# Transformer layer with attention, convolution and a Strassen-form gated feed-forward

A Trainium2 kernel in Tile, and a series of changes to it. Each change is traced through the code, then its result is given.

The kernel computes one layer with attention and a gated convolution path, a mixing product with a layer norm, and a feed-forward part whose products use seven block products (`p1` to `p7`) per tile. Each float32 operand is split into a high and a low F32R part, and `three` sums three matmuls in PSUM. In the feed-forward part the generator `left` makes operands of the products into `self.W`; `refill` advances it while `held` plus the next cost stays within `RING = 9`, the buffer count of tag `w`. `up(g)` consumes the first kind of operand against the sets `self.X` and stores to DRAM gated results, among them `self.VM` for the samples, and weight sums in `self.TW`; `down(g)` multiplies the results by `w_down` and finishes with a norm. The framework records every access to a tile or DRAM tensor in program order and places the semaphores, so what the code must get right is that order, the slot counts and the start flags of the matmul groups.

## The inputs

The reference program's inputs, by name, type and shape:

~~~text
x_prompt: float32 [1, 2048, 1024]
x_sample: float32 [1, 32, 1024]
cache_k: float32 [1, 1, 2048, 8, 64]
cache_v: float32 [1, 1, 2048, 8, 64]
cache_logf: float32 [1, 1, 2048, 8]
state_mix_conv: float32 [1, 1, 2, 512]
state_ffn_conv: float32 [1, 1, 2, 2816]
w_in: float32 [1, 1024, 3080]
b_f: float32 [1, 8]
conv_w: float32 [1, 3, 512]
conv_b: float32 [1, 512]
w_out: float32 [1, 1024, 1024]
ln1_g: float32 [1, 1024]
ln1_b: float32 [1, 1024]
w_up: float32 [1, 1024, 5632]
ffn_conv_w: float32 [1, 3, 2816]
ffn_conv_b: float32 [1, 2816]
w_down: float32 [1, 2816, 1024]
ln2_g: float32 [1, 1024]
ln2_b: float32 [1, 1024]
~~~

## The kernel

This version passes the check below. Parts that the changes do not touch are left out, as marked.

~~~python
from contextlib import ExitStack
import concourse.bass as bass
import concourse.tile as tile
from concourse import mybir
from concourse._compat import with_exitstack
F32 = mybir.dt.float32
F32R = mybir.dt.float32r
BF16 = mybir.dt.bfloat16
AF = mybir.ActivationFunctionType
ALU = mybir.AluOpType
AX = mybir.AxisListType
PSUM = bass.MemoryType.PSUM
DRAM = bass.MemoryType.DRAM
T = 2048
TS = 32
DM = 1024
KD = 8
H = 8
NG = 4
GT = 512
FF = 2816
NF = 22
NK = 11
PAIRED = [f // 2 + NK * (f % 2) for f in range(NF)]
ALPHA = 2.0 ** 0.25
EPS = 1e-5
def width(j):
    return GT + TS if j == 0 else GT
def wide(g):
    return 528 if g == 0 else 512
class Stores:
    def __init__(self, dma):
        self.dma = dma
        self.waiting = []
    def __call__(self, out, in_):
        self.waiting.append((out, in_))
    def flush(self):
        for out, in_ in self.waiting:
            self.dma(out, in_)
        self.waiting = []
    def take(self, other):
        self.waiting += other.waiting
        other.waiting = []
class Kernel:
    HP = 40
    def __init__(self, tc, ins, outs):
        self.tc = tc
        self.nc = tc.nc
        self.i = ins
        self.o = outs
    def dma(self, out, in_, eng=None):
        plain = lambda a: a.bitcast(F32) if a.dtype == F32R else a
        (eng or self.nc.sync).dma_start(plain(out), plain(in_))
    def hi(self, out, in_, eng):
        nc = self.nc
        if eng == "pool":
            nc.gpsimd.tensor_scalar(out, in_, 1.0, 1.0, op0=ALU.mult, op1=ALU.mult)
        elif eng == "act":
            nc.scalar.copy(out, in_)
        else:
            nc.vector.tensor_copy(out, in_)
    def lo(self, out, in_, hi):
        self.nc.vector.tensor_tensor(out=out, in0=in_, in1=hi.bitcast(F32), op=ALU.subtract)
    def three(self, out, sh, sl, mh, ml, start, stop, **kw):
        mm = self.nc.tensor.matmul
        mm(out, sh, mh, start=start, stop=False, **kw)
        mm(out, sh, ml, start=False, stop=False, **kw)
        mm(out, sl, mh, start=False, stop=stop, **kw)
    def constants(self, cp):
        nc = self.nc
        self.ident = cp.tile([128, 128], F32, name="ident")
        nc.gpsimd.memset(self.ident, 0.0)
        nc.gpsimd.affine_select(out=self.ident, in_=self.ident, compare_op=ALU.not_equal, fill=1.0,
                                base=0, pattern=[[-1, 128]], channel_multiplier=1)
    def attention_constants(self, cp):
        nc = self.nc
        self.tri = cp.tile([128, GT + 1], F32R, name="tri")
# ... lines 78 to 81 left out
        self.mask = cp.tile([128, GT], F32, name="mask")
# ... lines 83 to 85 left out
        self.bf = cp.tile([128, 8], F32, name="bf")
        self.cw = cp.tile([128, 4, 4], F32, name="cw")
        self.halo_u = cp.tile([128, 4, 2], F32, name="halo_u")
        nc.vector.memset(self.halo_u, 0.0)
        self.state_u = cp.tile([128, 4, 2], F32, name="state_u")
        self.base = cp.tile([8, 1], F32, name="base")
        nc.vector.memset(self.base, 0.0)
    def scratch(self, dp):
        t = lambda n, s, d=F32: dp.tile(s, d, name=n)
# ... lines 95 to 110 left out
    def load_x(self, j, xp, wide=None):
        n = width(j)
        self.x = []
        for k in range(KD):
            if wide and k >= 2:
                if k % 3 == 2:
                    big = wide.tile([128, 2176], F32, tag="p", bufs=5, name="xw")
                r = big[:, n * ((k + 1) % 3):n * ((k + 1) % 3) + n]
            else:
                r = xp.tile([128, GT + TS], F32, tag="xr", bufs=2, name="xr")[:, :n]
            self.dma(r, self.i["xt0"][k] if j == 0 else self.i["xt"][j - 1, k])
            a = xp.tile([128, 640], F32R, tag="xh", bufs=8, name="xh")[:, :n]
            b = xp.tile([128, 640], F32R, tag="xl", bufs=8, name="xl")[:, :n]
# ... lines 124 to 126 left out
    def pieces(self, wp):
# ... lines 128 to 132 left out
        for t, n, b in (("wr", 1056, 2), ("wh", 1152, 3), ("wl", 1152, 3), ("pad", 112, 1)):
            wp.tile([128, n], F32 if t in ("wr", "pad") else F32R, tag=t, bufs=b, name="at" + t)
# ... lines 135 to 137 left out
    def fetch(self, upto):
        wp = self.wp
        for s in range(len(self.halves), min(upto, 2 * len(self.order))):
            src, w = self.order[s // 2]
            cuts = [slice(0, 4)] if s else [slice(0, 1), slice(1, 2), slice(2, 4)]
            r = wp.tile([128, 4, 264], F32, tag="wr", bufs=2, name="wr")[:, :, :w]
            a, b = (wp.tile([128, 1152], F32R, tag=t, bufs=3, name=t)[:, :4 * w].rearrange("p (k c) -> p k c", k=4)
# ... lines 145 to 150 left out
    def weights(self):
        p = self.piece
        self.piece += 1
        self.fetch(2 * p + 2)
        return self.halves[2 * p] + self.halves[2 * p + 1]
    def ahead(self):
        self.fetch(2 * self.piece + 1)
        if self.piece == len(self.order):
            self.fetch_out(1)
    def fetch_out(self, upto, tiles=None):
        for k in range(len(self.out), upto):
            r = self.wp.tile([128, 4, 264], F32, tag="wr", bufs=2, name="wor").rearrange("p a b -> p (a b)")[:, :DM]
            if tiles:
                a, b = tiles(k)
            else:
                a, b = (self.wp.tile([128, 1152], F32R, tag=t, bufs=3, name=t)[:, :DM] for t in ("wh", "wl"))
            self.dma(r, self.i["w_out"][128 * k:128 * k + 128])
            self.hi(a, r, "act" if tiles else "pool")
            self.lo(b, r, a)
            self.out.append((a, b))
    def product(self, j, w, half, acc):
        sl = slice(128 * half, 128 * half + 128)
        out = []
        for c0, c1 in ([(0, GT)] if j else [(0, 272), (272, 544)]):
            ps = acc()[:, :c1 - c0]
            for k in range(KD):
                (wh, wl), (xh, xl) = w[k], self.x[k]
                self.three(ps, wh[:, sl], wl[:, sl], xh[:, c0:c1], xl[:, c0:c1], k == 0, k == KD - 1)
                if k % 2 and k < KD - 1:
                    yield 1.3 * (c1 - c0) / GT
            out.append((ps, slice(c0, c1)))
        return out
    def outputs(self, banks):
        out = []
        for ps, c in banks:
            if c.stop <= GT:
                out.append((ps, c.start, c.stop - c.start))
            else:
                out.append((ps[:, :GT - c.start], c.start, GT - c.start))
                out.append((ps[:, GT - c.start:], GT + 2, c.stop - GT))
        return out
    def qkv(self, j, pools, acc):
# ... lines 193 to 203 left out
        def keys(m, banks):
            st.flush()
            f = ev.tile([128, GT + TS], F32, tag="kf", bufs=2, name="kf")
            a = ev.tile([128, GT + TS], F32R, tag="kh", bufs=2, name="kh")
            b = ev.tile([128, GT + TS], F32R, tag="kl", bufs=2, name="kl")
# ... lines 209 to 221 left out
        def queries(m, banks):
            st.flush()
            f = ev.tile([128, GT + TS], F32, tag="kf", bufs=2, name="qf")
            a = ev.tile([128, GT + TS], F32R, tag="kh", bufs=2, name="qh")
            b = ev.tile([128, GT + TS], F32R, tag="kl", bufs=2, name="ql")
# ... lines 227 to 232 left out
        lt = ev.tile([128, 5, 8], F32, tag="lt", bufs=1, name="lt")
        if j == 0:
            nc.vector.memset(lt[:, 4, :], 0.0)
        def values(q, w, t):
# ... lines 237 to 246 left out
            f = ev.tile([128, 256], F32, tag="vf", bufs=2, name="vf")[:rows]
# ... lines 248 to 250 left out
            s = ev.tile([128, 4, 128], F32R, tag="vs", bufs=2, name="vs")[:rows]
# ... lines 252 to 261 left out
        def forget():
            nt = 4 if j else 5
            e = lambda nm: ev.tile([128, 5, 8], F32, tag="fg_" + nm, bufs=1, name=nm)[:, :nt]
            z = lt[:, :nt]
            lf = ev.tile([128, 5, 8], F32, tag="lf", bufs=1, name="lf")
# ... lines 267 to 278 left out
        def gates():
# ... lines 280 to 282 left out
            c = ev.tile([8, GT + TS], F32, tag="kf", bufs=2, name="cf")[:, :GT]
# ... lines 284 to 286 left out
            if j == 0:
# ... lines 288 to 291 left out
                c = ev.tile([8, GT + TS], F32, tag="kf", bufs=2, name="cfs")[:, :TS]
# ... lines 293 to 315 left out
    def conv(self, j, half, pools, acc):
# ... lines 317 to 323 left out
        for e in range(2):
# ... lines 325 to 327 left out
            u = ev.tile([128, GT + TS + 4], F32, tag="u", bufs=2, name="u")
            c = ev.tile([128, GT + TS + 4], F32, tag="c", bufs=1, name="c")
# ... lines 330 to 347 left out
            y = ev.tile([128, GT + TS + 2], F32, tag="y", bufs=3, name="y")[:, :wd]
# ... lines 349 to 367 left out
    def gate_parts(self, ev, lf):
        rows, nt = lf.shape[:2]
        s = ev.tile([128, 2, 4, 8], F32R, tag="lfs", bufs=2, name="lfs")[:rows, :, :nt]
        self.hi(s[:, 0], lf, "dve")
        self.lo(s[:, 1], lf, s[:, 0])
        return s
    def sums(self, ps, s, shift):
        rows, _, nt = s.shape[:3]
        n = ps.shape[1]
        order = [(0, 0)] + [(x, t) for t in range(1, nt) for x in range(2)] + [(1, 0)]
        for m, (x, t) in enumerate(order):
            self.nc.tensor.matmul(ps[:, 128 * t:], s[:, x, t, :], self.tri[:rows, shift:shift + n - 128 * t],
                                  start=(m == 0), stop=(m == len(order) - 1))
    def rows(self, ev, st, c, dst, n):
        a = ev.tile([8, GT + TS], F32R, tag="kh", bufs=2, name="ch")[:, :n]
        b = ev.tile([8, GT + TS], F32R, tag="kl", bufs=2, name="cl")[:, :n]
        self.hi(a, c, "dve")
        self.lo(b, c, a)
        st(dst[:, 128], a)
        st(dst[:, 130], b)
    def cache_gates(self, ev, acc):
        nc = self.nc
        lf = ev.tile([128, 256], F32, tag="vf", bufs=2, name="clf")[:, :128].rearrange("p (t h) -> p t h", t=16)
        self.dma(lf, self.i["clogf"])
        base = ev.tile([8, 1], F32, tag="cbase", bufs=1, name="cbase")
        nc.vector.memset(base, 0.0)
        st = Stores(self.dma)
        for g in range(NG):
# ... lines 396 to 399 left out
            c = ev.tile([8, GT + TS], F32, tag="kf", bufs=2, name="cfc")[:, :GT]
# ... lines 401 to 411 left out
    def cache_keys(self, ev, ms):
        st = Stores(self.dma)
        for m in ms:
            for c in range(4):
                f = ev.tile([128, GT + TS], F32, tag="kf", bufs=2, name="ckf")[:, :GT]
                a = ev.tile([128, GT + TS], F32R, tag="kh", bufs=2, name="ckh")[:, :GT]
                b = ev.tile([128, GT + TS], F32R, tag="kl", bufs=2, name="ckl")[:, :GT]
# ... lines 419 to 444 left out
    def softmax(self, p, mx, n):
        nc = self.nc
        neg, tot, r = (mx[:, x:x + 1] for x in range(3))
        nc.vector.reduce_max(out=neg, in_=mx[:, 4:4 + n], axis=AX.X, negate=True)
        nc.scalar.activation(p, p, AF.Exp, bias=neg, accum_out=tot)
        nc.vector.reciprocal(r, tot)
        nc.gpsimd.tensor_scalar(p, p, r, 1.0, op0=ALU.mult, op1=ALU.mult)
    def attend(self, j, at, mmp, ptp, op):
        nc = self.nc
        st = Stores(self.dma)
        def load(h, j=j):
            q1 = at.tile([128, GT], F32R, tag="q1", bufs=2, name="q1")
# ... lines 457 to 461 left out
            for c in range(j + 1):
                a = at.tile([128, GT], F32R, tag="k1", bufs=5, name="k1")
                b = at.tile([66, GT], F32R, tag="k2", bufs=5, name="k2")
# ... lines 465 to 469 left out
        def load_v(h):
            vv = []
            for c in range(j + 1):
                v = at.tile([128, 4, 128], F32R, tag="vv", bufs=5, name="vv")
                self.dma(v, self.VS[c][h // 4][h % 4])
                vv.append(v)
            return vv
        def scores(h, i, ins):
            q1, q2, k1, k2 = ins
            qs = slice(128 * i, 128 * i + 128)
            p = at.tile([128, 2176], F32, tag="p", bufs=5, name="p")
            mx = at.tile([128, 16], F32, tag="mx", bufs=3, name="mx")
            for c in range(j + 1):
                w = GT if c < j else 128 * (i + 1)
                s = mmp.tile([128, GT], F32, tag="mm", name=f"s{j}s")[:, :w]
# ... lines 485 to 490 left out
        def values(h, pair, ps, vv):
            st.flush()
            o = op.tile([128, 256], F32, tag="o", name=f"o{j}o")
            nk = 4 * j + 2 * pair + 2
            def transposed(m):
                last = m == nk // 2 - 1
                pt = ptp.tile([128, GT], F32, tag="pt", name=f"pt{j}t")
# ... lines 498 to 502 left out
                ph = at.tile([128, GT], F32R, tag="ph", bufs=4, name="ph")
                pl = at.tile([128, GT], F32R, tag="pl", bufs=4, name="pl")
# ... lines 505 to 526 left out
            t0 = at.tile([128, 256], F32, tag="ot", bufs=2, name="ot")[:64]
            nc.scalar.copy(t0, o[64:128])
            t1 = at.tile([128, 256], F32, tag="os", bufs=2, name="os")[:64]
# ... lines 530 to 553 left out
    def attend_sample(self, qs, ev, at, mmp, ptp):
        nc = self.nc
        self.stores.flush()
        for q in qs:
            z1 = ev.tile([128, GT + TS], F32R, tag="kf", bufs=2, name="z1")[:, :GT].rearrange("p (h c) -> p h c", h=4)
# ... lines 559 to 567 left out
            p = at.tile([128, 2176], F32, tag="p", bufs=5, name="psm")[:, :T + TS]
            mx = at.tile([128, 16], F32, tag="mx", bufs=3, name="mxs")
            for c in range(5):
                w = GT if c < 4 else TS
                s = mmp.tile([128, GT], F32, tag="mm", name="ss")[:, :w]
                for e in range(4):
                    a = ev.tile([128, GT + TS], F32R, tag="kh", bufs=2, name="k1s")[:, :w]
                    b = ev.tile([128, GT + TS], F32R, tag="kl", bufs=2, name="k2s")[:66, :w]
# ... lines 576 to 585 left out
            o = mmp.tile([128, 4, 128], F32, tag="mm", name="osm")
            for c in range(5):
                nb = 4 if c < 4 else 1
                rows = 128 if c < 4 else TS
                pt = ptp.tile([128, GT], F32, tag="pt", name="pts")
# ... lines 591 to 593 left out
                ph = at.tile([128, GT], F32R, tag="ph", bufs=4, name="phs")
                pl = at.tile([128, GT], F32R, tag="pl", bufs=4, name="pls")
# ... lines 596 to 598 left out
                for b in range(nb):
                    v = ev.tile([128, 4, 128], F32R, tag="vs", bufs=2, name="vvs")[:rows]
                    if c < 4:
                        t = 4 * c + b
                        f = ev.tile([128, 256], F32, tag="vf", bufs=2, name="cvf")
# ... lines 604 to 613 left out
            t0 = at.tile([128, 256], F32, tag="ot", bufs=2, name="ots")[:, :128]
# ... lines 615 to 617 left out
            t1 = at.tile([128, 256], F32, tag="os", bufs=2, name="oss")[:, :64]
            nc.vector.tensor_tensor(out=t1, in0=t0[:, 0:64], in1=t0[:, 64:128], op=ALU.add)
            pt = ptp.tile([64, 128], F32, tag="pt", name="ptx")
            nc.tensor.transpose(pt, t1, self.ident)
            t2 = at.tile([128, 256], F32, tag="ot", bufs=2, name="ox")[:64, :128]
# ... lines 623 to 625 left out
    def norm(self, sp, out, y, rows, g, b, parts, order=(0, 1), deep=2):
        nc = self.nc
        st = sp.tile([128, 2, 6], F32, tag="st", bufs=deep, name="st")[:rows]
# ... lines 629 to 634 left out
        mv = sp.tile([128, 2], F32, tag="mv", bufs=2, name="mv")[:rows]
        nc.vector.bn_aggr(mv, st.rearrange("p a b -> p (a b)"))
        w = sp.tile([128, 4], F32, tag="sw", bufs=2, name="sw")[:rows]
# ... lines 638 to 646 left out
    def row(self, n):
        return self.rp.tile([128, 1060], F32, tag="row", bufs=6, name="row")[:, :n]
    def bank(self, pp):
        return pp.tile([128, 2, GT], F32, tag="b", bufs=4, name="b")
# ... lines 651 to 674 left out
    def mix(self, ra, sb, pp):
        nc = self.nc
        st = self.mst = Stores(self.dma)
        raw = lambda: ra.tile([128, DM], F32, tag="raw", bufs=3, name="m")
        def load(t, eng=None):
            rows = 128 if t < 16 else TS
            if t < 16:
                m = raw().rearrange("p (k c) -> p k c", k=KD)
                mh, ml = (ra.tile([128, KD, 128], F32R, tag=f"m{x}{t % 2}", bufs=1, name="m" + x) for x in "hl")
            else:
                m = raw().rearrange("p (k c) -> p k c", k=KD)[:, :, :rows]
                r = self.rp.tile([128, 1060], F32R, tag="row", bufs=6, name="ms")[:, :2 * KD * TS]
# ... lines 687 to 692 left out
            return mh, ml, pp.tile([128, DM], F32, tag="mix", bufs=3, name="mix")[:rows]
        def product(ins, half, k):
            mh, ml, ps = ins
            cs = slice(GT * half, GT * half + GT)
            self.three(ps[:, cs], mh[:, k, :], ml[:, k, :], wh[k][:, cs], wl[k][:, cs], k == 0, k == KD - 1)
        def finish(t, ps):
            rows = 128 if t < 16 else TS
            x = self.wp.tile([128, 4, 264], F32, tag="wr", bufs=2, name="x").rearrange("p a b -> p (a b)")[:rows, :DM]
# ... lines 701 to 709 left out
        xt = lambda: pp.tile([128, GT], F32, tag="xt", bufs=2, name="pxt")
        first = {16: load(16, nc.scalar)}
        first[0] = load(0, nc.scalar)
        g = ra.tile([128, DM], F32, tag="g1", bufs=1, name="g1")
        be = ra.tile([128, DM], F32, tag="b1", bufs=1, name="b1")
        first[1] = load(1, nc.scalar)
        self.fetch_out(3)
        self.fetch_out(KD, lambda k: [ra.tile([128, DM], F32R, tag=f"wo{x}{k}", bufs=1, name="wo" + x) for x in "hl"])
        ra.tile([128, 64], F32, tag="pad", bufs=1, name="pad")
# ... lines 719 to 740 left out
    def feed_constants(self, fc):
        nc = self.nc
        t = lambda nm, *s: fc.tile([128, *s], F32, name=nm)
        self.fw, self.halo, self.state, self.news = t("fw", NF, 4), t("halo", NF, 2), t("state", NF, 2), t("news", NF, 2)
        self.dma(self.fw, self.i["fconv"])
        nc.vector.memset(self.halo, 0.0)
        self.dma(self.state, self.i["sffn"])
    SETS = ("b11", "b21", "b22", "t1", "t3", "t2", "t4")
    def open_sets(self, pool, names):
        for s in names:
            x = pool.tile([128, 2, 2176], F32R, tag=s, bufs=1, name="x" + s)
            self.X[s] = [x[:, :, :4 * n].rearrange("p x (k c) -> p x k c", k=4) for n in (wide(0), wide(1))]
    def split(self, w, src, hi="act"):
        self.hi(w[0], src, hi)
        self.lo(w[1], src, w[0])
    def factors(self, a, b):
        sub = lambda o, x, y: self.nc.vector.tensor_tensor(out=o, in0=x, in1=y, op=ALU.subtract)
        b11, b21, b12, b22 = a[:, 0:4], a[:, 4:8], b[:, 0:4], b[:, 4:8]
        yield "b11", b11
        yield "b21", b21
        yield "b22", b22
        sub(b11, b12, b11)
        yield "t1", b11
        sub(b12, b22, b12)
        yield "t3", b12
        sub(b22, b22, b11)
        yield "t2", b22
        sub(b21, b21, b22)
        yield "t4", b21
    LATE = ("t2", "t3", "t4")
# ... lines 771 to 783 left out
    def late(self, s):
        for q in range(2):
            v = self.row(1056).rearrange("p (k c) -> p k c", k=2)
            ks = slice(2 * q, 2 * q + 2)
            self.dma(v, self.TD[s][:, ks])
            self.split([self.X[s][0][:, x, ks] for x in range(2)], v)
    def build(self):
        for k in range(4):
            r = self.fp.tile([128, 1060], F32, tag="z", bufs=1, name="r")[:, :2 * GT].rearrange("p (r c) -> p r c", r=2)
            q = [self.fp.tile([128, 4, 128], F32, tag="s", bufs=2, name="q").rearrange("p a b -> p (a b)")
                 for _ in range(2)]
            self.dma(r, self.XT[k])
            for x in range(2):
                self.dma(q[x], self.XT[k + 4][:, x])
            yield
            sub = lambda o, x, y: self.nc.vector.tensor_tensor(out=o, in0=x, in1=y, op=ALU.subtract)
            b11, b12, b21, b22 = r[:, 0], r[:, 1], q[0], q[1]
            src = {"b11": b11, "b21": b21, "b22": b22, "t1": b11, "t3": b12, "t2": b22, "t4": b21}
            todo = {"t1": (b12, b11), "t3": (b22, b12), "t2": (b22, b11), "t4": (b21, b22)}
            for s in self.SETS:
                if s in todo:
                    sub(src[s], *todo[s])
                self.split([self.X[s][1][:, x, k] for x in range(2)], src[s])
                yield
    DOWN = ("p2", "p1", "p5", "p6", "p3", "p7", "p4")
    def steps(self, g):
        out = []
        sample = iter(range(NF if g == 0 else 0))
        for p in self.DOWN:
            for k in range(NK):
                out.append(("d", g, p, k))
                for _, f in list(zip(range((5, 5, 4, 4, 4)[k - 5] if 5 <= k < 10 else 0), sample)):
                    out.append(("s", f))
        return out
    def sources(self, g, p, k):
        wd = lambda r, c: self.i["w_down"][128 * (k + NK * r):128 * (k + NK * r) + 128, GT * c:GT * c + GT]
        a, b, s, d = self.V[g][k]
        tw = self.TW[k]
        half = lambda v, h: v.rearrange("p (q h c) -> p q h c", q=4, h=2)[:, :, h]
        return {"p1": (half(a, 0), wd(0, 0)), "p7": (half(a, 1), tw[:, 1]),
                "p2": (half(b, 0), wd(1, 0)), "p4": (half(b, 1), tw[:, 2]),
                "p5": (s[:, 0:GT].rearrange("p (q c) -> p q c", q=4), tw[:, 0]),
                "p6": (s[:, GT:].rearrange("p (q c) -> p q c", q=4), tw[:, 3]),
                "p3": (d.rearrange("p (q c) -> p q c", q=4), wd(1, 1))}[p]
    RING = 9
    def left(self):
        nc = self.nc
        add = lambda o, x, y, op: nc.vector.tensor_tensor(out=o, in0=x, in1=y, op=op)
        part = lambda: self.fp.tile([128, 2, 4, 128], F32R, tag="w", bufs=self.RING, name="wp")
        raw = lambda: self.rp.tile([128, DM], F32, tag="wr", bufs=4, name="wr")
# ... lines 834 to 837 left out
        R = {}
        def load(key):
            r = raw()
            if key[0] == "u":
# ... lines 842 to 858 left out
        def more(n=0):
            free[0] += n
            while ahead[0] and free[0] >= (2 if ahead[0][0] == "u" else 1):
                free[0] -= 2 if ahead[0][0] == "u" else 1
                load(ahead[0])
                ahead[0] = next(queue, None)
        S = {}
        def blocks(g, f):
            r, a = (x.rearrange("p (a b) -> p a b", a=8) for x in R["u", g, f])
            return r[:, 0:4], r[:, 4:8], a[:, 0:4], a[:, 4:8]
        def sums(g, f):
            if (g, f) not in S:
                a11, a12, a21, a22 = blocks(g, f)
                s1, s2 = (self.fp.tile([128, 4, 128], F32, tag="s", bufs=2, name="s") for _ in range(2))
                add(s1, a21, a22, ALU.add)
                add(s2, s1, a11, ALU.subtract)
                S[g, f] = s1, s2
            return S[g, f]
        def of(g, f, p):
            a11, a12, a21, a22 = blocks(g, f)
            if p == "p7":
                add(a21, a11, a21, ALU.subtract)
            if p == "p3":
                add(a12, a12, sums(g, f)[1], ALU.subtract)
            return {"p1": lambda: a11, "p2": lambda: a12, "p4": lambda: a22, "p7": lambda: a21, "p3": lambda: a12,
                    "p5": lambda: sums(g, f)[0], "p6": lambda: sums(g, f)[1]}[p]()
        def item(g, f, p):
            v = of(g, f, p)
            w = part()
            self.split([w[:, 0], w[:, 1]], v)
            self.W[g, f, p] = w
# ... lines 890 to 895 left out
        for p, v in (("p1", a11), ("p2", a12)):
            w = as_part(self.rp.tile([128, DM], F32R, tag="wr", bufs=4, name="w" + p))
# ... lines 898 to 900 left out
        w = as_part(self.rp.tile([128, 1060], F32R, tag="row", bufs=6, name="wp5"))
# ... lines 902 to 907 left out
        for g in range(2):
            for f in range(NF + 1):
# ... lines 910 to 912 left out
                elif f < NF:
                    while ("u", g, f) not in R:
                        yield
                    yield 1
                    item(g, f, todo.pop(0))
                if f:
                    for p in ("p4", "p3"):
                        yield 1
                        item(g, f - 1, p)
                    R.pop(("u", g, f - 1))
                    S.pop((g, f - 1))
                    more(2)
                if f < NF:
                    for p in todo:
                        yield 1
                        item(g, f, p)
            if g == 0:
                sm, self.gated = [], False
            for key in self.steps(g):
                if key[0] == "s" and not len(sm):
                    while not self.gated:
                        yield
                    m = raw()[:, :NF * TS].rearrange("p (f c) -> p f c", f=NF)
                    self.dma(m, self.VM)
                    for q in range(2):
                        v = self.fp.tile([128, DM], F32R, tag="yx", bufs=2, name="sm")[:, :NK * 2 * TS]
                        v = v.rearrange("p (f x c) -> p f x c", f=NK, x=2)
                        self.split([v[:, :, 0], v[:, :, 1]], m[:, NK * q:NK * q + NK])
                        sm += [v[:, f] for f in range(NK)]
                yield 2
                r = R.pop(key)
                parts = []
                for h in range(2):
                    v = part().rearrange("p x a b -> p x (a b)")
                    self.split([v[:, 0], v[:, 1]], r[:, GT * h:GT * h + GT])
                    parts.append(v)
                self.W[key] = (sm[key[1]], parts) if key[0] == "s" else parts
                more(1)
    def refill(self, most=100):
        if self.cost is None:
            self.cost = next(self.made)
        while self.cost and most and self.held + self.cost <= self.RING:
            self.held += self.cost
            self.cost = next(self.made, 0)
            most -= 1
    def up(self, g, eb, pp, starts=()):
# ... lines 959 to 961 left out
        add = lambda o, x, y, op=ALU.add: nc.vector.tensor_tensor(out=o, in0=x, in1=y, op=op)
        starts = list(starts)
        def bank():
            ps = self.bank(pp)
            return ps[:, :, :264] if g == 0 else ps[:, 0]
        def product(ps, f, p, s, start):
            w, x = self.W.pop((g, f, p)), self.X[s][g]
            for b, (c0, c1) in enumerate(cuts):
                out = ps[:, b] if g == 0 else ps
                for k in range(4):
                    self.three(out, w[:, 0, k], w[:, 1, k], x[:, 0, k, c0:c1], x[:, 1, k, c0:c1],
                               start and k == 0, k == 3, skip_group_check=not start)
            self.held -= 1
        def parts(ps, to, h, off, samples):
            prompt = to[:, off:off + 2 * GT]
            if g:
                return [(ps.rearrange("p (q c) -> p q c", q=4),
                         prompt.rearrange("p (q h c) -> p q h c", q=4, h=2)[:, :, h])]
            return [(ps[:, :, 0:256].rearrange("p b (q c) -> p b q c", q=2),
                     prompt.rearrange("p (b q h c) -> p b q h c", b=2, q=2, h=2)[:, :, :, h]),
                    (ps[:, :, 256:264], to[:, samples + 16 * h:samples + 16 * h + 16].rearrange("p (b c) -> p b c", b=2))]
        w = 2 * GT + (TS + 2 if g == 0 else 0)
        live = {}
        def p1(f):
            a, gt, val = bank(), self.row(1060), self.row(2 * n)
            live[f] = [a, gt, val, None]
            product(a, f, "p1", "b11", True)
            nc.vector.tensor_copy(gt[:, 0:2], self.halo[:, PAIRED[f]])
            if g == 0:
                nc.vector.tensor_copy(gt[:, 2 * GT + 2:2 * GT + 4], self.state[:, PAIRED[f]])
            with self.tc.high_priority(60):
                for s, o in parts(a, gt, 0, 2, 2 * GT + 4):
                    nc.scalar.copy(o, s)
        def p2(f):
            e = bank()
            product(e, f, "p2", "b21", True)
            with self.tc.high_priority(60):
                for s, o in parts(e, live[f][1], 0, 2, 2 * GT + 4):
                    add(o, s, o)
        def p6(f):
            a, gt = live[f][:2]
            product(a, f, "p6", "t2", False)
            with self.tc.high_priority(60):
                for s, o in parts(a, gt, 1, 2, 2 * GT + 4):
                    nc.scalar.copy(o, s)
        def p5(f):
            live[f][3] = c = bank()
            product(c, f, "p5", "t1", True)
        def p7(f):
            a, gt, val, c = live[f]
            product(a, f, "p7", "t3", False)
            with self.tc.high_priority(60):
                for s, o in parts(a, val, 1, 0, 2 * GT):
                    nc.scalar.copy(o, s)
            with self.tc.high_priority(60):
                for s, o in parts(c, val, 1, 0, 2 * GT):
                    add(o, s, o)
        def p4(f):
            a, gt, val, c = live[f]
            product(a, f, "p4", "t4", False)
            with self.tc.high_priority(60):
                for s, o in parts(a, val, 0, 0, 2 * GT):
                    nc.scalar.copy(o, s)
        def p3(f):
# ... lines 1026 to 1033 left out
            z = eb.tile([128, 1060], F32, tag="z", bufs=1, name="z")[:, :w]
            live[f][3] = z
            nc.scalar.activation(z, gt[:, 0:w], AF.Identity, bias=self.fw[:, PAIRED[f], 3:4], scale=self.fw[:, PAIRED[f], 0:1])
        def taps(f):
            a, gt, val, z = live[f]
            for tap in (1, 2):
                nc.vector.scalar_tensor_tensor(out=z, in0=gt[:, tap:tap + w], scalar=self.fw[:, PAIRED[f], tap:tap + 1],
                                               in1=z, op0=ALU.mult, op1=ALU.add)
        def gate(f):
            z = live[f][3]
            nc.scalar.activation(z, z, AF.Silu)
        def close(f):
            a, gt, val, z = live.pop(f)
            add(val[:, :2 * GT], val[:, :2 * GT], z[:, :2 * GT], ALU.mult)
            if g == 0:
                add(val[:, 2 * GT:], val[:, 2 * GT:], z[:, 2 * GT + 2:], ALU.mult)
                self.dma(self.VM[:, PAIRED[f]], val[:, 2 * GT:])
            if f % 2:
                sums(f // 2, self.even_val, val)
            else:
                self.even_val = val
        pool = lambda o, x, y, op: nc.gpsimd.tensor_tensor(out=o, in0=x, in1=y, op=op)
        extra = lambda: eb.tile([128, DM], F32, tag="yx", bufs=2, name="yx")
        later = []
        def after(n, fn):
            later.append([n, fn])
        def sums(k, va, vb):
# ... lines 1061 to 1072 left out
            after(5, lambda: self.dma(d.rearrange("p (q c) -> p q c", q=4), a12))
        def weight_sums(x):
            k, cs = x // 2, slice(256 * (x % 2), 256 * (x % 2) + 256)
            t = extra().rearrange("p (b c) -> p b c", b=4)
            for r in range(2):
                rows = 128 * (k + NK * r)
                self.dma(t[:, 2 * r:2 * r + 2],
                         self.i["w_down"][rows:rows + 128].rearrange("p (h c) -> p h c", h=2)[:, :, cs])
            pool(t[:, 0], t[:, 1], t[:, 0], ALU.subtract)
            pool(t[:, 1], t[:, 3], t[:, 1], ALU.subtract)
            pool(t[:, 3], t[:, 3], t[:, 0], ALU.subtract)
            pool(t[:, 2], t[:, 2], t[:, 3], ALU.subtract)
            after(4, lambda: self.dma(self.TW[k][:, :, cs], t))
        for f in range(NF + 1):
# ... lines 1087 to 1098 left out
            if f:
                steps.append(lambda: gate(f - 1))
            if f < NF:
                steps += [lambda: p6(f)] if late else [lambda: p2(f)]
            if f:
                steps.append(lambda: close(f - 1))
            if f < NF:
                steps.append(lambda: p7(f))
            for s in steps:
                s()
                if starts:
                    starts.pop(0)()
                for x in later:
                    x[0] -= 1
                for x in [x for x in later if not x[0]]:
                    later.remove(x)
                    x[1]()
                self.refill()
            if g == 0:
                for x in range(NF):
                    if 1 + x * 20 // NF == f:
                        weight_sums(x)
        for x in later:
            x[1]()
        self.gated = True
        if g:
            self.dma(self.o["ffnp"], self.halo)
        else:
            self.dma(self.o["ffns"], self.news)
    def down(self, g, sb, pp):
        nc = self.nc
        build = self.build() if g == 0 else iter(())
        spare = lambda: sb.tile([128, DM], F32, tag="yx", bufs=2, name="y")
        self.K = {}
        y = {}
        todo = []
        def residual(t, tile):
            y[t] = tile[:128 if t < 16 else TS]
            self.dma(y[t], self.AX[t] if t < 16 else self.AXs)
        def finish(t, order):
            rows = 128 if t < 16 else TS
            norm = self.norm(sb, y[t], y[t], rows, self.g2, self.b2, None, order, 6)
            yield from norm
            self.dma(self.o["y"][128 * t:128 * t + 128] if t < 16 else self.o["ys"], y[t])
            y.pop(t)
        def work():
            while todo:
                try:
                    next(todo[0])
                    return
                except StopIteration:
                    todo.pop(0)
        def take(s, h, c):
            def of(q):
                o = y[8 * g + 2 * q + h][:, GT * c:GT * c + GT]
                with self.tc.high_priority(60):
                    nc.vector.tensor_tensor(out=o, in0=self.K[s][q], in1=o, op=ALU.add)
            return of
        def banks():
            b = [self.bank(pp) for _ in range(2)]
            return [b[q // 2][:, q % 2] for q in range(4)]
        def sample(f):
            m, ws = self.W.pop(("s", f))
            start, stop = f == 0, f == NF - 1
            both = m.rearrange("p x c -> p (x c)")
            for h in range(2):
                steps = [(2 * TS, both, 0), (TS, m[:, 0], 1)]
                for rr, mm, x in (reversed(steps) if stop else steps):
                    nc.tensor.matmul(small[:rr, h], mm, ws[h][:, x], start=start and x == 0, stop=stop and x == 0)
            self.held -= 2
            self.refill()
        def product(p, s, start, each, head=0, tail=0):
            if start:
                self.K[s] = banks()
            def add(q, k):
                v, w = self.W["d", g, p, k]
                qs = slice(128 * q, 128 * q + 128)
                self.three(self.K[s][q], v[:, 0, qs], v[:, 1, qs], w[:, 0], w[:, 1],
                           start and k == 0, k == NK - 1, skip_group_check=not start)
            def free(k):
                self.W.pop(("d", g, p, k))
                self.held -= 2
                self.refill()
                work()
                if p != "p2" and k % 2 == 0:
                    next(build, None)
            for q in range(4):
                for k in range(head):
                    add(q, k)
            for k in range(NK - tail):
                if k >= head:
                    for q in range(4):
                        add(q, k)
                if k >= head - 1:
                    for x in range(head if k == head - 1 else 1):
                        free(k - (head - 1 - x) if k == head - 1 else k)
                        if p == "p2" and g == 0:
                            while [w for w in self.W if w[0] == "s"]:
                                sample(min(w[1] for w in self.W if w[0] == "s"))
            for q in range(4):
                for k in range(NK - tail, NK):
                    add(q, k)
                if q == 3:
                    for k in range(NK - tail, NK):
                        free(k)
                each(q)
        if g == 0:
            small = pp.tile([128, 2, GT], F32, tag="b", bufs=4, name="bs")
        for q in range(4):
            residual(8 * g + 2 * q, self.row(DM))
        product("p2", "b", True, take("b", 0, 0), head=2)
        if g == 0:
            residual(16, self.row(DM))
            low = self.row(DM)[:TS]
            for h in range(2):
                cs = slice(GT * h, GT * h + GT)
                nc.scalar.copy(low[:, cs], small[TS:2 * TS, h])
                nc.vector.tensor_tensor(out=y[16][:, cs], in0=small[:TS, h], in1=y[16][:, cs], op=ALU.add)
            nc.vector.tensor_tensor(out=y[16], in0=low, in1=y[16], op=ALU.add)
            todo.append(finish(16, (0, 1)))
        product("p1", "a", True, take("a", 0, 0), head=2 if g == 0 else 0)
        for q in range(4):
            residual(8 * g + 2 * q + 1, self.row(DM) if q < 2 else spare())
        product("p5", "b", True, take("b", 1, 1))
        product("p6", "a", False, take("a", 0, 1))
        product("p3", "b", False, take("b", 0, 1))
        todo += [finish(8 * g + 2 * q, (0, 1)) for q in range(4)]
        product("p7", "a", False, take("a", 1, 1), tail=2)
        ends = [finish(8 * g + 2 * q + 1, (1, 0)) for q in range(4)]
        firsts = iter(ends)
        def first():
            for e in firsts:
                next(e)
                yield
        todo.append(first())
        last = take("a", 1, 0)
        def end(q):
            last(q)
            next(ends[q])
            if q:
                for _ in ends[q - 1]:
                    pass
        product("p4", "a", False, end, head=2, tail=4)
        for _ in ends[3]:
            pass
        for _ in build:
            pass
    def run(self):
        tc, nc = self.tc, self.nc
        with ExitStack() as top:
            cp = top.enter_context(tc.tile_pool(name="const", bufs=1))
            self.constants(cp)
            self.scratch(top.enter_context(tc.tile_pool(name="scratch", bufs=1, space=DRAM)))
            wst = ExitStack()
            wpool = lambda nm, **kw: wst.enter_context(tc.tile_pool(name=nm, **kw))
            with ExitStack() as st:
                pool = lambda nm, bufs=1, **kw: st.enter_context(tc.tile_pool(name=nm, bufs=bufs, **kw))
                acon = pool("acon")
                self.attention_constants(acon)
                at, ev, xp, wp = pool("at"), pool("ev"), pool("xp"), wpool("wp", bufs=1, side="right")
                pools = (xp, wp, ev)
                acon.tile([128, 48], F32, tag="pad", bufs=1, name="pad")
                ev.tile([128, 16], F32, tag="pad", bufs=1, name="pad")
# ... lines 1262 to 1265 left out
                for tag, n in (("p", 5), ("q1", 2), ("k1", 5), ("k2", 5), ("vv", 5), ("ph", 4), ("pl", 4)):
                    at.tile([128, 2176 if tag == "p" else GT], F32, tag=tag, bufs=n, name="at" + tag)
                self.q2 = [at.tile([66, GT], F32R, name=f"q2{i}") for i in range(3)]
# ... lines 1269 to 1273 left out
                acc = lambda: mmp.tile([128, GT], F32, tag="mm", name=f"pm")
                qkv = lambda j: self.qkv(j, pools, acc)
                conv = lambda j, half: self.conv(j, half, pools, acc)
                sample = lambda q: self.attend_sample([q], ev, at, mmp, ptp)
                attend = lambda j: self.attend(j, at, mmp, ptp, op)
                merge([(0, [qkv(0), conv(0, 0)])])
                merge([(24, [attend(0)]), (97, [qkv(1), conv(1, 0)]), (8, [self.cache_gates(ev, acc), self.cache_keys(ev, (0, 1))])])
                merge([(72, [attend(1)]), (97, [qkv(2), conv(2, 0)]), (12, [self.cache_keys(ev, (2, 3))])])
                merge([(114, [attend(2)]), (150, [qkv(3), together([(44, [sample(0)]), (48, [conv(3, 0)])])])])
                merge([(165, [attend(3)]), (178, [conv(0, 1), together([(44, [sample(1)]), (60, [conv(1, 1), conv(2, 1)])]), conv(3, 1)])])
                self.stores.flush()
            opened = lambda st: lambda nm, **kw: st.enter_context(
                tc.tile_pool(name=nm, bufs=1, reuse_waits="tile", **kw))
            pool = opened(top)
            self.feed_constants(pool("fc"))
            xs = pool("sets")
            self.X = {}
            self.open_sets(xs, [s for s in self.SETS if s not in self.LATE])
            self.rp = pool("rows")
            self.W, self.made, self.held, self.cost = {}, self.left(), 0, None
            right = lambda st: lambda nm, **kw: opened(st)(nm, side="right", **kw)
            with ExitStack() as st:
                pool = right(st)
                last = self.mix(pool("mix"), pool("norm1"), opened(st)("mixp", space=PSUM))
            wst.close()
            self.fp = fp = right(top)("feed")
            pp = opened(top)("feedp", space=PSUM)
            fp.tile([128, DM], F32, tag="yx", bufs=2, name="yx")
            fp.tile([128, 1060], F32, tag="z", bufs=1, name="z")
            fp.tile([128, 4, 128], F32, tag="s", bufs=2, name="s")
            self.refill()
            self.open_sets(fp, self.LATE)
            self.g2, self.b2 = (fp.tile([128, DM], F32, name=nm) for nm in ("g2", "b2"))
            fp.tile([128, 112], F32, tag="pad", bufs=1, name="pad")
            def turn():
                ps = self.bank(pp)
                self.turn(last, lambda it=iter(range(2)): ps[:, next(it)], self.mst)
                self.mst.flush()
            def norms():
                self.dma(self.g2, self.i["ln2_g"].to_broadcast([128, DM]))
                self.dma(self.b2, self.i["ln2_b"].to_broadcast([128, DM]))
# ... lines 1315 to 1334 left out
def merge(streams):
    for _ in together(streams):
        pass
# ... lines 1338 to 1380 left out
OUTS = {
# ... lines 1382 to 1394 left out
def kernel(**inputs):
# ... lines 1396 to 1400 left out
    ins = {n: nc.dram_tensor(f"in_{n}", x.shape, mybir.dt.from_np(x.dtype), kind="ExternalInput").ap()
           for n, x in arrays.items()}
    outs = {n: nc.dram_tensor(f"out_{n}", s, F32, kind="ExternalOutput").ap() for n, s in OUTS.items()}
# ... lines 1404 to 1424 left out
~~~

## The check

Each version is built for the chip and then run in the instruction-level simulator with its race detector on. The run must end, and the outputs must be finite and agree with the reference within bounds. A version can fail by a data race (a PSUM bank conflict among them), a semaphore race, a deadlock, NaN or inf, wrong values, a read of memory that it has not written, or a refusal by the build. The simulator fills memory that was never written with NaN and refuses most reads of bytes that still belong to an earlier tile. Tile gives a tile its slot at its first write; tiles of one tag take their slots in the order in which the code first writes them, while other ready work may be reordered; a deadlock over slots is found when the kernel is built.

## Change 1, to the kernel above

~~~diff
--- before.py
+++ after.py
@@ -164,7 +164,7 @@
                 a, b = tiles(k)
             else:
                 a, b = (self.wp.tile([128, 1152], F32R, tag=t, bufs=3, name=t)[:, :DM] for t in ("wh", "wl"))
-            self.dma(r, self.i["w_out"][128 * k:128 * k + 128])
+            self.dma(r, self.i["w_out"][128 * k:128 * k + 128], self.nc.scalar if tiles else None)
             self.hi(a, r, "act" if tiles else "pool")
             self.lo(b, r, a)
             self.out.append((a, b))
@@ -812,7 +812,7 @@
         for p in self.DOWN:
             for k in range(NK):
                 out.append(("d", g, p, k))
-                for _, f in list(zip(range((5, 5, 4, 4, 4)[k - 5] if 5 <= k < 10 else 0), sample)):
+                for _, f in list(zip(range((0, 3, 3, 3, 3, 2)[min(k, 5)]), sample)):
                     out.append(("s", f))
         return out
     def sources(self, g, p, k):
@@ -1114,10 +1114,8 @@
                     later.remove(x)
                     x[1]()
                 self.refill()
-            if g == 0:
-                for x in range(NF):
-                    if 1 + x * 20 // NF == f:
-                        weight_sums(x)
+            if g == 0 and 0 < f:
+                weight_sums(f - 1)
         for x in later:
             x[1]()
         self.gated = True
@@ -1180,7 +1178,7 @@
                 self.held -= 2
                 self.refill()
                 work()
-                if p != "p2" and k % 2 == 0:
+                if p != "p2":
                     next(build, None)
             for q in range(4):
                 for k in range(head):
~~~

The change issues some `w_out` loads from the scalar queue, schedules the sample steps from the second `p2` step, calls `weight_sums` once per iteration from `f = 1`, and advances `build` at every `k`. Two things are to be checked: whether `left` loads `self.VM` only after the last `close` has stored to it, and whether every `TW` piece is stored before `sources` reads it.

`left` sets `self.gated` to False after the last up operand of `g == 0` is made, while `up(0)` has still to pop that operand. The steps then give `p2` entries 0 and 1 and the first `s`, where the generator yields None until the flag is True. `up` sets it after its loop over `f`, so all 22 `close` stores precede `self.dma(m, self.VM)` in program order, and the load waits for them. `product("p2", ..., head=2)` needs only entries 0 and 1 before `free(0)`, which calls `refill` again. Four times 3 and five times 2 make 22 samples; `range` stands first in `zip`, so none is dropped.

`weight_sums(f - 1)` runs for `f` from 1 to 22: `x` from 0 to 21, two halves `cs` for each `k`. Stores still waiting in `later` go out before the flag is set. The first reader of `TW` is `p5`, 20 `d` and 22 `s` steps beyond the gate, while raw loads have four `wr` slots. Every piece is stored first.

Verdict: it passes the check.

Result: the version passed the check.

## Change 2, on top of change 1

~~~diff
--- before.py
+++ after.py
@@ -164,7 +164,7 @@
                 a, b = tiles(k)
             else:
                 a, b = (self.wp.tile([128, 1152], F32R, tag=t, bufs=3, name=t)[:, :DM] for t in ("wh", "wl"))
-            self.dma(r, self.i["w_out"][128 * k:128 * k + 128], self.nc.scalar if tiles else None)
+            self.dma(r, self.i["w_out"][128 * k:128 * k + 128])
             self.hi(a, r, "act" if tiles else "pool")
             self.lo(b, r, a)
             self.out.append((a, b))
@@ -796,7 +796,7 @@
             for x in range(2):
                 self.dma(q[x], self.XT[k + 4][:, x])
             yield
-            sub = lambda o, x, y: self.nc.vector.tensor_tensor(out=o, in0=x, in1=y, op=ALU.subtract)
+            sub = lambda o, x, y: self.nc.gpsimd.tensor_tensor(out=o, in0=x, in1=y, op=ALU.subtract)
             b11, b12, b21, b22 = r[:, 0], r[:, 1], q[0], q[1]
             src = {"b11": b11, "b21": b21, "b22": b22, "t1": b11, "t3": b12, "t2": b22, "t4": b21}
             todo = {"t1": (b12, b11), "t3": (b22, b12), "t2": (b22, b11), "t4": (b21, b22)}
@@ -812,7 +812,7 @@
         for p in self.DOWN:
             for k in range(NK):
                 out.append(("d", g, p, k))
-                for _, f in list(zip(range((0, 3, 3, 3, 3, 2)[min(k, 5)]), sample)):
+                for _, f in list(zip(range((5, 5, 4, 4, 4)[k - 5] if 5 <= k < 10 else 0), sample)):
                     out.append(("s", f))
         return out
     def sources(self, g, p, k):
@@ -944,7 +944,12 @@
                 parts = []
                 for h in range(2):
                     v = part().rearrange("p x a b -> p x (a b)")
-                    self.split([v[:, 0], v[:, 1]], r[:, GT * h:GT * h + GT])
+                    w = r[:, GT * h:GT * h + GT]
+                    if key[0] == "s" and h:
+                        self.hi(v[:, 0], w, "act")
+                        nc.gpsimd.tensor_tensor(out=v[:, 1], in0=w, in1=v[:, 0].bitcast(F32), op=ALU.subtract)
+                    else:
+                        self.split([v[:, 0], v[:, 1]], w)
                     parts.append(v)
                 self.W[key] = (sm[key[1]], parts) if key[0] == "s" else parts
                 more(1)
@@ -1178,7 +1183,7 @@
                 self.held -= 2
                 self.refill()
                 work()
-                if p != "p2":
+                if p != "p2" and k % 2 == 0:
                     next(build, None)
             for q in range(4):
                 for k in range(head):
~~~

The change restores three earlier schedules and moves the subtractions of `build`, and the low half of each sample step's second weight part, to GpSimd. Two things are to be checked: whether every operand of the moved subtractions lies in SBUF and the in-place updates in `build` keep their order, and whether `v[:, 1]` is formed from the `v[:, 0]` that the scalar engine has written.

In `build`, `r` and both `q` come from `self.fp`, the pool `feed`, opened without a PSUM space. The Trainium skill, page "PSUM — Partial Sum Buffer", bars GpSimd from PSUM; these operands lie in SBUF, so they are legal. `SETS` splits `b11`, `b21` and `b22` before any update. Then `t1` overwrites `b11`, `t3` overwrites `b12`, `t2` overwrites `b22` using the new `b11`, and `t4` overwrites `b21` using the new `b22`. Each `sub` follows the splits of the old value in program order, and the framework makes GpSimd wait for the scalar and vector readers and makes the next split wait for GpSimd. The order holds.

For a sample with `h == 1`, `self.hi(v[:, 0], w, "act")` is a scalar copy. The GpSimd subtraction then names `v[:, 0].bitcast(F32)` as `in1`, the same bytes of the same tile, so it waits for that copy; `v` and `w` are SBUF tiles. The result is the difference that `lo` computes. The restored counts 5, 5, 4, 4, 4 still list 22 samples, behind the same gate.

Verdict: it passes the check.

Result: the version passed the check.

## Change 3, on top of change 1

~~~diff
--- before.py
+++ after.py
@@ -812,7 +812,7 @@
         for p in self.DOWN:
             for k in range(NK):
                 out.append(("d", g, p, k))
-                for _, f in list(zip(range((0, 3, 3, 3, 3, 2)[min(k, 5)]), sample)):
+                for _, f in list(zip(range((5, 5, 4, 4, 4)[k - 5] if 5 <= k < 10 else 0), sample)):
                     out.append(("s", f))
         return out
     def sources(self, g, p, k):
@@ -927,11 +927,9 @@
                         yield 1
                         item(g, f, p)
             if g == 0:
-                sm, self.gated = [], False
+                sm = []
             for key in self.steps(g):
                 if key[0] == "s" and not len(sm):
-                    while not self.gated:
-                        yield
                     m = raw()[:, :NF * TS].rearrange("p (f c) -> p f c", f=NF)
                     self.dma(m, self.VM)
                     for q in range(2):
@@ -1118,7 +1116,6 @@
                 weight_sums(f - 1)
         for x in later:
             x[1]()
-        self.gated = True
         if g:
             self.dma(self.o["ffnp"], self.halo)
         else:
@@ -1201,7 +1198,7 @@
                         free(k)
                 each(q)
         if g == 0:
-            small = pp.tile([128, 2, GT], F32, tag="b", bufs=4, name="bs")
+            small = self.bank(pp)
         for q in range(4):
             residual(8 * g + 2 * q, self.row(DM))
         product("p2", "b", True, take("b", 0, 0), head=2)
~~~

The change returns the sample steps to `k` from 5 to 9, removes the `self.gated` flag and its wait, and allocates `small` through `self.bank`. Two things are to be checked: whether `RING` and `held` alone keep `left` from loading `self.VM` before the last `close` has stored to it, and whether `small` keeps the shape, tag and buffer count of the former tile.

Counts 5, 5, 4, 4, 4 for `k` from 5 to 9 put six `p2` entries, `k` from 0 to 5, before the first `s`. Each costs 2. With no up operand left, `refill` grants four, `held` is 8, and a fifth would make 10 against `RING = 9`. Only `free` in `down` gives such a cost back. The load of `self.VM` runs when the generator resumes after the grant of the sixth entry, which needs `free(0)` and `free(1)` of `down(0)`. That function multiplies the output of `up(0)`, so all 22 `close` stores stand earlier in program order. Ring and `held` suffice.

`bank` returns `pp.tile([128, 2, GT], F32, tag="b", bufs=4, name="b")`: the same pool, shape, type, tag and buffer count, with only the name different. `self.K["b"]` takes two slots and `small` one. `self.K["a"]` needs two in `p1`; one is free, and `small` gives up its own after the copies into `low` and the adds into `y[16]`, which stand before `p1`. The slots suffice.

Verdict: it passes the check.

Result: the version passed the check.

## Change 4, on top of change 3

~~~diff
--- before.py
+++ after.py
@@ -812,7 +812,7 @@
         for p in self.DOWN:
             for k in range(NK):
                 out.append(("d", g, p, k))
-                for _, f in list(zip(range((5, 5, 4, 4, 4)[k - 5] if 5 <= k < 10 else 0), sample)):
+                for _, f in list(zip(range((0, 3, 3, 3, 3, 2)[min(k, 5)]), sample)):
                     out.append(("s", f))
         return out
     def sources(self, g, p, k):
~~~

The change makes the sample steps follow the `p2` steps from `k = 1`, up to three at a time, with no `self.gated` wait present. Two things are to be checked: whether `refill` can reach the load of `self.VM` only after the last `close` in `up` has stored to it, and whether `steps` still lists each sample `f` exactly once and in order.

Every step of `up(0)` is followed by `self.refill()`. At `f = 21` the step just before `close(20)` is `p6(21)` or `p2(21)`, and `p1(21)` came earlier because it creates `live[f]`. The operands of `f = 20` are all popped, so at most five of the seven for `f = 21` remain, at cost 1 each. `p2` entries 0 and 1 add 4, and 5 + 4 = 9 satisfies `<= self.RING`. Granting entry 1 resumes `left`, which makes it, meets the first `s` and issues `self.dma(m, self.VM)` before it yields another cost.

`close(20)` and `close(21)` store to `self.VM` only after that. A load waits for stores before it in program order, never for later ones, so slices `PAIRED[20] = 10` and `PAIRED[21] = 21` are read unwritten, as NaN.

In `steps`, `range` is the first argument of `zip`, so four times 3 and five times 2 list each `f` from 0 to 21 once, in order. That list is right; the load of `self.VM` is too early.

Verdict: it produces NaN or inf.

Result: the version produced NaN or inf.

~~~text
NonfiniteError: vm_206 has 8192 nan elements, 9.090909090909092%
~~~

## Change 5, to the kernel above

~~~diff
--- before.py
+++ after.py
@@ -748,7 +748,7 @@
     SETS = ("b11", "b21", "b22", "t1", "t3", "t2", "t4")
     def open_sets(self, pool, names):
         for s in names:
-            x = pool.tile([128, 2, 2176], F32R, tag=s, bufs=1, name="x" + s)
+            x = self.XR[s] = pool.tile([128, 2, 2176], F32R, tag=s, bufs=1, name="x" + s)
             self.X[s] = [x[:, :, :4 * n].rearrange("p x (k c) -> p x k c", k=4) for n in (wide(0), wide(1))]
     def split(self, w, src, hi="act"):
         self.hi(w[0], src, hi)
@@ -939,11 +939,16 @@
                         v = v.rearrange("p (f x c) -> p f x c", f=NK, x=2)
                         self.split([v[:, :, 0], v[:, :, 1]], m[:, NK * q:NK * q + NK])
                         sm += [v[:, f] for f in range(NK)]
-                yield 2
+                own = g and key[2] == "p4"
+                yield 1e-6 if own else 2
                 r = R.pop(key)
                 parts = []
                 for h in range(2):
-                    v = part().rearrange("p x a b -> p x (a b)")
+                    if own:
+                        n = 2 * key[3] + h
+                        v = self.XR[self.SETS[n // 4]][:, :, GT * (n % 4):GT * (n % 4) + GT]
+                    else:
+                        v = part().rearrange("p x a b -> p x (a b)")
                     self.split([v[:, 0], v[:, 1]], r[:, GT * h:GT * h + GT])
                     parts.append(v)
                 self.W[key] = (sm[key[1]], parts) if key[0] == "s" else parts
@@ -1177,9 +1182,10 @@
                            start and k == 0, k == NK - 1, skip_group_check=not start)
             def free(k):
                 self.W.pop(("d", g, p, k))
-                self.held -= 2
+                self.held -= 1e-6 if g and p == "p4" else 2
                 self.refill()
-                work()
+                if not g or p != "p7" or k % 2 == 0 and k < NK - 2:
+                    work()
                 if p != "p2" and k % 2 == 0:
                     next(build, None)
             for q in range(4):
@@ -1198,6 +1204,8 @@
             for q in range(4):
                 for k in range(NK - tail, NK):
                     add(q, k)
+                    if tail == NK and k % 2 == 0:
+                        work()
                 if q == 3:
                     for k in range(NK - tail, NK):
                         free(k)
@@ -1233,12 +1241,14 @@
         todo.append(first())
         last = take("a", 1, 0)
         def end(q):
+            while todo:
+                work()
             last(q)
             next(ends[q])
             if q:
                 for _ in ends[q - 1]:
                     pass
-        product("p4", "a", False, end, head=2, tail=4)
+        product("p4", "a", False, end, head=0 if g else 2, tail=NK if g else 4)
         for _ in ends[3]:
             pass
         for _ in build:
@@ -1287,7 +1297,7 @@
             pool = opened(top)
             self.feed_constants(pool("fc"))
             xs = pool("sets")
-            self.X = {}
+            self.X, self.XR = {}, {}
             self.open_sets(xs, [s for s in self.SETS if s not in self.LATE])
             self.rp = pool("rows")
             self.W, self.made, self.held, self.cost = {}, self.left(), 0, None
~~~

The change writes the second group's `p4` operands into the `XR` set tiles at a nominal ring cost and runs that product with all of `k` in the tail. Two things are to be checked: whether no product still needs the `X` sets when those operands overwrite them, and whether all `p4` entries of `self.W` and the first part of each `ends` norm exist before use.

With `g == 1`, `p4` stands last in `DOWN`, behind 66 other `d` entries at cost 2. Four fit in `RING`, so entry 10 of `p7` is granted in `free(6)` of `p7`, after 62 frees in `down(1)`. Only then are `p4` operands written. The readers `self.X[s][g]` are the matmuls of `up(1)`, whose output `down(1)` multiplies, so they precede in program order; `X` and `XR` view one tile, so the writes wait for them. `n` runs from 0 to 21: sets 0 to 5, columns up to 2048 of 2176, no overlap.

After that grant `held` is 8, and eleven costs of 1e-6 leave it below 9, so all 11 `p4` entries are made at once. `head=0, tail=NK` skips the first two loops and reads them for each `q`, and frees them at `q == 3`. `end(0)` runs `while todo: work()`, which empties `todo`, `first()` included. Every `ends` norm has therefore advanced once, after the `p7` adds, before `last(q)` and its second `next`.

Verdict: it passes the check.

Result: the version passed the check.

## Change 6, on top of change 1

~~~diff
--- before.py
+++ after.py
@@ -812,7 +812,7 @@
         for p in self.DOWN:
             for k in range(NK):
                 out.append(("d", g, p, k))
-                for _, f in list(zip(range((0, 3, 3, 3, 3, 2)[min(k, 5)]), sample)):
+                for f in [f for f, _ in zip(sample, range((0, 3, 3, 3, 3, 2)[min(k, 5)]))]:
                     out.append(("s", f))
         return out
     def sources(self, g, p, k):
~~~

The change rewrites the loop in `steps` that draws sample indices, so that `zip` takes from `sample` before it takes from the `range`. Two things are to be checked: whether `steps(0)` still lists every `f` from 0 to `NF - 1` exactly once, and whether the matmuls into `small` include the one that starts the accumulation at `f == 0` and the one that stops it.

`zip(sample, range(n))` takes from `sample` first and throws that value away when the range is exhausted. At `k = 0` the range is empty, so `f = 0` is lost. At `k = 1` the values 1, 2, 3 are kept and 4 is lost; then 8, 12 and 16 go the same way, and 19 at `k = 5`. At `k = 6`, 20 and 21 are kept. `steps(0)` lists 16 of 22.

In `sample`, `start` is `f == 0` and `stop` is `f == NF - 1`. The stop is issued, the start never. The first matmul into `small`, for `f = 1`, accumulates. `up(0)` has taken at least three banks for each of 22 `f` over the four slots of tag `b`, so the bytes under `small` belong to an earlier `b` tile with its written bits set in columns 0 to 263. The Trainium skill, page "PSUM — Partial Sum Buffer", says such a matmul adds where the bit is set. It reads the earlier tile's bytes, and the read is refused.

The six missing terms are a second fault, seen only in a comparison after the run.

Verdict: it reads memory that it has not written, or goes out of bounds.

Result: the version read memory that it had not written, or went out of bounds.

~~~text
RuntimeError: Attempt to read data for psum tensor bs_20316 (id: 959) accessed memory that's potentially conflicting with
  - b_20008 (line 650, 
~~~

## Change 7, on top of change 5

~~~diff
--- before.py
+++ after.py
@@ -809,11 +809,14 @@
     def steps(self, g):
         out = []
         sample = iter(range(NF if g == 0 else 0))
-        for p in self.DOWN:
+        for p in self.DOWN[:-1] if g else self.DOWN:
             for k in range(NK):
                 out.append(("d", g, p, k))
                 for _, f in list(zip(range((5, 5, 4, 4, 4)[k - 5] if 5 <= k < 10 else 0), sample)):
                     out.append(("s", f))
+                n = k + NK * ("p5", "p6", "p3").index(p) if g and p in ("p5", "p6", "p3") else 0
+                if n % 3 == 2:
+                    out.append(("d", g, "p4", n // 3))
         return out
     def sources(self, g, p, k):
         wd = lambda r, c: self.i["w_down"][128 * (k + NK * r):128 * (k + NK * r) + 128, GT * c:GT * c + GT]
@@ -1182,10 +1185,9 @@
                            start and k == 0, k == NK - 1, skip_group_check=not start)
             def free(k):
                 self.W.pop(("d", g, p, k))
-                self.held -= 1e-6 if g and p == "p4" else 2
+                self.held -= 2
                 self.refill()
-                if not g or p != "p7" or k % 2 == 0 and k < NK - 2:
-                    work()
+                work()
                 if p != "p2" and k % 2 == 0:
                     next(build, None)
             for q in range(4):
~~~

The change spreads the second group's `p4` steps among its `p5`, `p6` and `p3` steps, and makes `free` subtract 2 and call `work` in every case. Two things are to be checked: whether the `X` sets are no longer needed when the earlier `p4` splits overwrite them, and whether `held` still bounds the live `w` tiles by `RING` while any steps remain to be made.

The first `p4` step now follows `p5` entry 2: 25 other `d` entries of cost 2 are granted by then, and four fit in `RING`, so 21 have been freed. Those frees happen in `down(1)`, the last of them during `p1`. It multiplies the output of `up(1)`, so the matmuls that read `self.X[s][1]` all precede in program order, and `XR` views the same tiles, so the splits wait for them. `n` takes the values 2, 5, up to 32, which gives `n // 3` from 0 to 10, each once. The sets are free.

`p4` parts lie in `XR` and use no `w` tile. Their eleven costs of 1e-6 leave `held` at 8.000011 with four entries live, and a fifth would pass 9, so at most eight `w` tiles exist. `free` takes 2 back for a `p4` entry of group 1 only at `q == 3` of the last product. The last step made is `p7` entry 10, already consumed, so `self.cost` is 0 and `refill` makes nothing. The added `work` calls only advance `todo`, which `end(0)` empties in any case.

Verdict: it passes the check.

Result: the version passed the check.

## Change 8, on top of change 1

~~~diff
--- before.py
+++ after.py
@@ -812,7 +812,7 @@
         for p in self.DOWN:
             for k in range(NK):
                 out.append(("d", g, p, k))
-                for _, f in list(zip(range((0, 3, 3, 3, 3, 2)[min(k, 5)]), sample)):
+                for f in [f for f, _ in zip(sample, range((0, 3, 3, 3, 3, 2)[min(k, 5)]))]:
                     out.append(("s", f))
         return out
     def sources(self, g, p, k):
@@ -1201,7 +1201,7 @@
                         free(k)
                 each(q)
         if g == 0:
-            small = pp.tile([128, 2, GT], F32, tag="b", bufs=4, name="bs")
+            small = self.bank(pp)
         for q in range(4):
             residual(8 * g + 2 * q, self.row(DM))
         product("p2", "b", True, take("b", 0, 0), head=2)
~~~

The change draws sample indices in `steps` with `sample` as the first argument of `zip`, and allocates `small` through `self.bank`. Two things are to be checked: whether `steps(0)` still lists every `f` from 0 to `NF - 1`, so that `sample` issues its start and stop matmuls, and whether `small` keeps the shape, tag and buffer count of the former tile.

With `sample` as the first argument, `zip` draws one value too many each time the range ends. The empty range at `k = 0` swallows `f = 0`, and later ranges swallow 4, 8, 12, 16 and 19. Sixteen values remain, 1 to 3 first and 20, 21 last. `sample` passes `start=start and x == 0` with `start = f == 0`, so no matmul into `small` starts the sum, while the one for `f = 21` does stop it.

`self.bank(pp)` gives `[128, 2, GT]`, F32, tag `b`, four buffers: the former tile under the name `b`. That place holds, but its slot is not fresh. `up(0)` went through the four slots with at least 66 banks, so the slot keeps an earlier `b` tile's sums, with written bits set in columns 0 to 263. By the Trainium skill, page "PSUM — Partial Sum Buffer", a matmul without the first flag adds where the bit is set. The matmul for `f = 1` therefore reads bytes of the earlier tile, which the simulator refuses. The six lost terms would only show in a later comparison.

Verdict: it reads memory that it has not written, or goes out of bounds.

Result: the version read memory that it had not written, or went out of bounds.

~~~text
RuntimeError: Attempt to read data for psum tensor b_20316 (id: 959) accessed memory that's potentially conflicting with
  - b_20008 (line 650, 
~~~

## Change 9, on top of change 7

~~~diff
--- before.py
+++ after.py
@@ -947,11 +947,7 @@
                 r = R.pop(key)
                 parts = []
                 for h in range(2):
-                    if own:
-                        n = 2 * key[3] + h
-                        v = self.XR[self.SETS[n // 4]][:, :, GT * (n % 4):GT * (n % 4) + GT]
-                    else:
-                        v = part().rearrange("p x a b -> p x (a b)")
+                    v = part().rearrange("p x a b -> p x (a b)")
                     self.split([v[:, 0], v[:, 1]], r[:, GT * h:GT * h + GT])
                     parts.append(v)
                 self.W[key] = (sm[key[1]], parts) if key[0] == "s" else parts
@@ -1185,9 +1181,10 @@
                            start and k == 0, k == NK - 1, skip_group_check=not start)
             def free(k):
                 self.W.pop(("d", g, p, k))
-                self.held -= 2
+                self.held -= 1e-6 if g and p == "p4" else 2
                 self.refill()
-                work()
+                if not g or p != "p7" or k % 2 == 0 and k < NK - 2:
+                    work()
                 if p != "p2" and k % 2 == 0:
                     next(build, None)
             for q in range(4):
~~~

The change puts the second group's `p4` operands into tiles from `part` instead of the `XR` sets, keeps their nominal cost, and skips some `work` calls during `p7`. Two things are to be checked: whether the `w` tiles live at once, `p4` parts included, fit in the `RING` slots, and whether every norm in `todo` has advanced as far as `end` requires.

Tag `w` has `RING = 9` slots and each entry takes two tiles from `part`. A `p4` entry adds only 1e-6 to `held`, so `refill` does not count its tiles. The order of first writes is `p5` 0 to 2, `p4` 0, `p5` 3 to 5, `p4` 1, `p5` 6 to 8, `p4` 2, `p5` 9, 10, `p6` 0, `p4` 3, `p6` 1. The `p5` tiles and those of `p6` 0 are consumed and released. The four `p4` entries keep eight slots.

`p6` 1 takes the ninth for its first part, and its second finds none. `add` for `p6` 1 needs both parts, so the first stays. The `p4` tiles are released by the `p4` matmuls, which accumulate into `self.K["a"]` after those of `p6` and `p7`. They wait for `p6` 1, which waits for a slot they hold. The blocked split also keeps its raw tile, so tag `wr` stops too.

The norms are in order: `end(0)` empties `todo` with `while todo: work()`, however many calls `p7` skips. The circle over `w` remains.

Verdict: it deadlocks.

Result: the version deadlocked.

~~~text
DeadlockException: Deadlock detected!
Tile wp_26297 (needed by I-26298, InstTensorCopy from kernel.py::59) is waiting for a slot of tag 'w' of pool 'feed' (bufs=9); all of that tag's slots are held by wp_26043, wp_26046, wp_26129, wp_26132, wp_26201, wp_26204, wp_26273, wp_26276, wp_26294.
Tile wr_26300 (needed by I-26301, InstDMACopy from kernel.py::53) is waiting for a slot of tag 'wr' (without tag= or offset=, a tile's tag is its name) of pool 'rows' (bufs=4); all of that tag's slots are held by wr_26228, wr_26249, wr_26270, wr_26279.
If the tiles on a line above must be live at the same time, raise bufs= for their tag or give some of them another tag.
  line 1413, in kernel: with tile.TileContext(nc) as tc:
~~~
